# A change to a kernel

A Trainium2 kernel in raw Bass for eight cores. Each change is traced through the code before it is run; then its result is given, and at the end why.

## The inputs

From the reference program:

~~~python
D_MODEL = 1024
BATCH = 8
SEQ = 4096
DEPTH = 1
MLA_HEADS = 8
MLA_NOPE_DIM = 64
MLA_ROPE_DIM = 32
MLA_V_DIM = 64
MLA_Q_RANK = 384
MLA_KV_RANK = 256
MLA_QK_DIM = MLA_NOPE_DIM + MLA_ROPE_DIM
RET_HEADS = 4
RET_QK_DIM = 64
RET_V_DIM = 128
CHUNK = 128
Q_BLOCK = 128
MLA_WIDTH = MLA_HEADS * MLA_V_DIM
RET_WIDTH = RET_HEADS * RET_V_DIM
D_MIX = MLA_WIDTH + RET_WIDTH
IN_SPLITS = (MLA_Q_RANK, MLA_KV_RANK, MLA_ROPE_DIM,
             RET_HEADS * RET_QK_DIM, RET_HEADS * RET_QK_DIM, RET_WIDTH, RET_WIDTH)
IN_COLS = sum(IN_SPLITS)
D_FF = ((8 * D_MODEL + 3 * 256 - 1) // (3 * 256)) * 256
ROPE_BASE = 10000.0
EPS = 1e-6
kernel_name = "hybrid_mla_retention_sandwich_adaln"
def setup_inputs(seed: int = 0) -> dict:
    key = jax.random.key(seed)
    ks = jax.random.split(key, 24)
    L = DEPTH
    nrm = lambda k, shape, fan_in: jax.random.normal(k, shape, jnp.float32) * fan_in ** -0.5
    gain = lambda k, n: 1.0 + 0.05 * jax.random.normal(k, (L, n), jnp.float32)
    return {
        "x": jax.random.normal(ks[0], (BATCH, SEQ, D_MODEL), jnp.float32),
        "c": jax.random.normal(ks[1], (BATCH, D_MODEL), jnp.float32),
        "positions": (jax.random.randint(ks[2], (BATCH, 1), 0, 512, jnp.int32)
                      + jnp.arange(SEQ, dtype=jnp.int32)[None, :]),
        "w_ada": 0.5 * nrm(ks[3], (L, D_MODEL, 6 * D_MODEL), D_MODEL),
        "b_ada": 0.01 * jax.random.normal(ks[4], (L, 6 * D_MODEL), jnp.float32),
        "pre_norm_mix": gain(ks[5], D_MODEL),
        "w_in": nrm(ks[6], (L, D_MODEL, IN_COLS), D_MODEL),
        "q_a_norm": gain(ks[7], MLA_Q_RANK),
        "w_q_b": nrm(ks[8], (L, MLA_Q_RANK, MLA_HEADS * MLA_QK_DIM), MLA_Q_RANK),
        "kv_a_norm": gain(ks[9], MLA_KV_RANK),
        "w_kv_b": nrm(ks[10], (L, MLA_KV_RANK, MLA_HEADS * (MLA_NOPE_DIM + MLA_V_DIM)), MLA_KV_RANK),
        "mla_out_norm": gain(ks[11], MLA_WIDTH),
        "ret_gn_gain": gain(ks[12], RET_WIDTH),
        "w_out": nrm(ks[13], (L, D_MIX, D_MODEL), D_MIX),
        "post_norm_mix": gain(ks[14], D_MODEL),
        "pre_norm_ffn": gain(ks[15], D_MODEL),
        "w_gate": nrm(ks[16], (L, D_MODEL, D_FF), D_MODEL),
        "w_up": nrm(ks[17], (L, D_MODEL, D_FF), D_MODEL),
        "w_down": nrm(ks[18], (L, D_FF, D_MODEL), D_FF),
        "post_norm_ffn": gain(ks[19], D_MODEL),
    }
~~~

## The kernel

This version passes the check below. Parts that the changes do not touch are left out, as marked.

~~~python
import contextlib
import numpy as np
import concourse.bass as bass
import concourse.mybir as mybir
from concourse.bass_utils import run_bass_kernel_spmd
F32 = mybir.dt.float32
BF16 = mybir.dt.bfloat16
I32 = mybir.dt.int32
AF = mybir.ActivationFunctionType
ALU = mybir.AluOpType
T = 4096
D = 1024
# ... lines 13 to 16 left out
EPS = 1e-6
# ... lines 18 to 28 left out
R2 = R1 + 5632
R3 = R2 + 4096
R4 = R3 + 24576
R6 = R4 + 8064
# ... lines 33 to 35 left out
R8 = R7 + 12288
R9 = R8 + 16384
R10 = R9 + 8192
GROUPS = [(0, 384), (384, 288), (672, 512), (1184, 512), (1696, 512)]
# ... lines 40 to 45 stand in the diff
_o = 0
for _nm, _n in (("gpre1", 8), ("gpre2", 8), ("qg", 3), ("kvg", 2), ("og", 8), ("bada", 48), ("dec", 2), ("epw", 4), ("invr", 1), ("invt", 48)):
# ... lines 48 to 54 left out
    def tick(self, *event, by=1):
        self.count += by
        self.at[event] = self.count
        return self.sem, by
# ... lines 59 to 68 left out
    def wait_ge(self, signal, *event):
        if self.counting:
            return
        v = signal.at[event]
        if v > self.passed.get(id(signal), 0):
            self.passed[id(signal)] = v
            self.e.wait_ge(signal.sem, v)
class Names:
    pass
def bcast(v, dims):
    return bass.AP(v.tensor, v.offset, [list(v.ap[0])] + [list(d) for d in dims])
def on_act(p):
    k = p[0]
    if k == "z":
        return p[3] == 0
    if k == "t":
        return p[2] % 2 == 1
# ... lines 86 to 92 stand in the diff
class Plan:
    def __init__(self):
        self.seat = {}
        self.users = {}
        self.turn = {}
# ... lines 98 to 101 left out
        self.items, rest = stage_b(self)
# ... lines 103 to 112 left out
    def score_events(self):
# ... lines 114 to 116 left out
        self.last_item = {}
        self.w_loads = {}
        left = {8 * si + h: 4 * s + 4 for si, s in enumerate(ORDER) for h in range(8)}
        for k, (si, units, now) in enumerate(self.items):
# ... lines 121 to 130 left out
        for i, (key, si) in enumerate(W_AT.items()):
            self.w_loads.setdefault(self.first_item[si] + 4, []).append(key)
        k6 = self.first_item[6]
        self.x6_load = {k6 + 4: [0, 1], k6 + 9: [2], k6 + 12: [3]}
# ... lines 135 to 140 stand in the diff
                if p[0] == "op" and p[3:] == (1, 3):
                    self.pool_at.setdefault(k + 2, []).append(p)
                elif p[0] == "yst":
                    self.pool_at.setdefault(k + (si < 6), []).append(p)
                elif p[0] == "fin":
# ... lines 146 to 153 stand in the diff
    def row_uses(self):
        at = []
        for i, st in enumerate(self.steps):
# ... lines 157 to 173 left out
        self.turn[ring] = i + 1
# ... lines 175 to 181 left out
    for c2 in range(4):
        P.sit(("t", 0, c2), X, "x")
    for sb in range(NSB):
# ... lines 185 to 227 left out
def bridge(P):
    lst = [("k", 0, t) for t in range(3)] + [("rk", 7), ("o", 6, 3), ("rq", 7), ("ck", 7), ("cqa", 7), ("cqb", 7)]
# ... lines 230 to 235 left out
    return lst
def out_pieces(si):
    lst = [("yst", si), ("yg", si, 0), ("yg", si, 1), ("yt", si, 0), ("yt", si, 1)]
    for j in range(4):
        for hf in range(2):
            lst += [("op", si, j, hf, q) for q in range(4)]
            if hf == 0 and j > 0:
                lst.append(("fin", si, j - 1))
            if hf == 0 and j + 2 < 4:
                lst.append(("yg", si, j + 2))
            if hf == 1 and j + 2 < 4:
# ... lines 247 to 256 stand in the diff
    units = []
    for h in range(8):
# ... lines 259 to 264 left out
def stage_b(P):
    items = []
# ... lines 267 to 306 stand in the diff
            elif si < NSB - 1:
                if jj in (4, 6, 8, 10):
                    now = [("x2", si + 1, (jj - 4) // 2)]
                if jj in (13, 14, 15, 16):
                    now = [("h2", si + 1, jj - 13)]
            steps.append(("f", si, jj, now))
        for j in range(4):
            for hf in range(2):
                now = []
                if si == 0:
                    if hf == 0:
                        now = [("x2", 1, j)]
                    elif j == 3:
                        now = [("h2", 1, c2) for c2 in range(4)]
# ... lines 321 to 323 left out
    for si, u, now in items:
# ... lines 325 to 327 left out
    for st in steps:
# ... lines 329 to 343 left out
def make_tiles(nc, m):
    def sb(name, off, cols, dt=F32):
        return nc.alloc_sbuf_tensor_at(name, [128, cols], dt, offset=BASE + off)[:, :]
# ... lines 347 to 358 left out
    m.a2 = sb("a2v", 1472, 8)
    m.sh2 = sb("sh2v", 1536, 8)
# ... lines 361 to 363 left out
    m.lst = ring("lst", 1920, 4, 16)
# ... lines 365 to 367 left out
    m.rd = ring("rd", 2688, 4, 16)
    m.yst = ring("yst", 2944, 2, 32)
    m.yag = ring("yag", 3200, 2, 16)
    m.ss = ring("ss", 3328, 2, 16)
    m.sv = ring("sv", 3456, 2, 16)
# ... lines 373 to 436 left out
    m.lat += [sb(f"lat{3 + i}", R8 + 8192 + 2048 * i, 1024, BF16) for i in range(4)]
    m.Q = ring("Q", R8, 2, 8 * 512, BF16)
    m.PT = ring("PT", R9, NPT, 1024, BF16)
# ... lines 440 to 446 stand in the diff
    m.yT = ring("yT", R1, 2, 1024, BF16)
    m.ygb = [sb("ygb0", R1 + 4096, 512, BF16), sb("ygb1", R4 + 6144, 512, BF16)]
# ... lines 449 to 465 left out
    m.h2T = [sb("h2T0", VZ + 8 * VROW, 4096, BF16), sb("h2T1", R1 + 28672, 4096, BF16)]
# ... lines 467 to 470 left out
    m.jk2 = sb("jk2", R5 + 10240, 512, BF16)
# ... lines 472 to 475 left out
class Signals:
    def __init__(self, ctx, nc):
# ... lines 478 to 483 left out
        self.made = sig("made")
        self.act_took = sig("act_took")
        self.dve_took = sig("dve_took")
        self.act_did = sig("act_did")
        self.dve_did = sig("dve_did")
        self.pool_did = sig("pool_did")
        self.scores = sig("scores")
# ... lines 491 to 493 left out
        self.normed = sig("normed")
# ... lines 495 to 526 left out
        self.s_x1 = sigs("s_x1", 2)
        self.l_xg = sigs("l_xg", 2)
# ... lines 529 to 534 stand in the diff
    if old is None:
        return
    if old[0] == "scores":
        pe.wait_ge(S.exps, len(P.items) - 1)
    elif old[0] == "sums":
        pe.wait_ge(S.normed, 63)
    else:
        pe.wait_ge(took(S, old), *old)
def pe_program(pe, m, S, P, dr):
    ps, pb = m.ps, m.pb
# ... lines 545 to 553 left out
    def turn(lst):
        x = None
        for out, i in lst:
            x = pe.e.transpose(out=out, in_=i, identity=m.identb)
        return x
    def tokens(sb, c2):
        b = bank_of(("t", sb, c2))
        pe.wait_ge(S.dve_did, "xn", sb, 3)
        turn([(pb[b][:, q * 512 + j * 128:q * 512 + (j + 1) * 128], m.xn[:, j * D + (c2 * 2 + q) * 128:j * D + (c2 * 2 + q + 1) * 128])
              for q in range(2) for j in range(4)]).then_inc(*S.made.tick("t", sb, c2))
    def z(sb, j, g):
        b = bank_of(("z", sb, j, g))
        pe.wait_ge(S.dve_took, "t", sb, 2)
        pe.wait_ge(S.act_took, "t", sb, 3)
# ... lines 568 to 575 left out
    def piece(p):
# ... lines 577 to 579 left out
        elif k in ("rk", "rq"):
# ... lines 581 to 655 left out
        elif k == "k":
            pr, t = p[1:]
# ... lines 658 to 662 left out
            else:
                pe.wait_ge(took(S, ("ck", 7)), "ck", 7)
                ck = m.ckT
            chain(ps[b], [(m.Wk[:, c * 512 + pr * 128:c * 512 + (pr + 1) * 128], ck[:, c * 512:(c + 1) * 512]) for c in range(2)]).then_inc(*S.made.tick(*p))
        elif k in ("qr", "qn"):
# ... lines 668 to 670 left out
            col = 512 + p[3] * 256 + p[2] * 128 if k == "qr" else p[2] * 128
            chain(ps[b], [(m.Wq[:, c * 1024 + col:c * 1024 + col + 128], cq[:, c * 512:(c + 1) * 512]) for c in range(3)]).then_inc(*S.made.tick(*p))
        elif k == "yt":
            si, j = p[1:]
            n = 4 * si + j
# ... lines 676 to 682 stand in the diff
            n = 4 * si + j
            key = ("op", si, j, hf, 3)
            if q == 0:
                bank_of(key)
                pe.wait_ge(S.dve_took, "yt", si, j)
# ... lines 688 to 693 left out
        elif k == "h2":
            si, c2 = p[1:]
# ... lines 696 to 699 left out
    def latent_q(si):
        cq = m.cqT[(0, 1)[si % 2 == 0]]
        if si == 0:
            pe.wait_ge(S.act_took, "cqa", 6)
# ... lines 704 to 710 left out
    for ch in range(4):
        pe.wait_ge(S.dve_did, "wab", ch)
        pe.wait_ge(S.act_did, "wab", ch)
# ... lines 714 to 717 left out
    for c2 in range(4):
        piece(("t", 0, c2))
    for sb, i, j, g, pieces in P.slots:
# ... lines 721 to 723 left out
    for p in P.bridge:
        piece(p)
# ... lines 726 to 728 left out
    for k in range(len(pend) + LOOK):
        if k < len(pend):
            si, units, now = pend[k]
            s = ORDER[si]
            if k == 0:
                pe.wait_ge(S.dve_took, "qn", 0, 3)
# ... lines 735 to 741 stand in the diff
                    pe.wait_ge(S.act_took, "k", 0, 7)
                    pe.wait_ge(S.dve_took, "k", 3, 7)
            if k >= 2:
                pe.wait_ge(S.exps, k - 2)
            else:
                for old in P.before_scores[2 * k:2 * k + 2]:
                    pe.wait_ge(took(S, old), *old)
            for b, u in enumerate(units):
                for h, kb, o, c0 in u:
                    t = kb // 4
                    if si == 0:
# ... lines 753 to 759 stand in the diff
            x.then_inc(*S.scores.tick(k))
        if k >= LOOK:
# ... lines 762 to 767 left out
            if i == 0:
                pe.wait_ge(S.act_took, "v", 6, 3)
# ... lines 770 to 772 left out
            for b, u in enumerate(units):
                for h, kb, o, c0 in u:
# ... lines 775 to 778 left out
                    if n not in begun:
                        if n >= 2:
                            pe.wait_ge(S.normed, n - 2)
                        else:
                            old = P.before_acc[n]
                            pe.wait_ge(took(S, old), *old)
# ... lines 785 to 789 left out
                    ended[n] = ended.get(n, 0) + 1
                    if ended[n] == 4 * s + 4:
                        x.then_inc(*S.weighed.tick(n))
        if k < len(pend):
            for p in pend[k][2]:
                piece(p)
    for st in P.steps:
        si = st[1]
        h2T = m.h2T[si % 2]
        if st[0] == "f":
            jj, now = st[2:]
# ... lines 801 to 807 stand in the diff
                if si == 0:
                    pe.wait_ge(S.l_w[(nm, g_)], 0)
                chain(ps[b], [(W[:, c * n * 128 + q_ * 128:c * n * 128 + (q_ + 1) * 128], h2T[:, c * 512:(c + 1) * 512]) for c in range(8)]).then_inc(
                    *S.made.tick(*key))
        else:
            j, hf, now = st[2:]
# ... lines 814 to 827 left out
def act_program(a, m, S, P, dr):
    ps, pb = m.ps, m.pb
    def run(out, in_, func, **kw):
        return a.e.activation(out=out, in_=in_, func=func, **kw)
    def squares(sb, j):
# ... lines 833 to 838 left out
        run(m.xn[:, j * D:(j + 1) * D], m.xt[n % 3], AF.Square, scale=1.0 / 32.0, accum_out=m.xst[n % 3][:, 0:1]).then_inc(*S.act_did.tick("sq", sb, j))
    def empty_tokens(sb, c2):
        b = P.seat[("t", sb, c2)][0]
        a.wait_ge(S.made, "t", sb, c2)
# ... lines 843 to 847 left out
        x.then_inc(*S.act_took.tick("t", sb, c2))
    def z_first(sb, j, g):
        b = P.seat[("z", sb, j, g)][0]
        n = 4 * sb + j
        if g in (0, 1):
# ... lines 853 to 856 left out
            if n >= 1:
                a.wait_ge(S.act_did, "zq", (n - 1) // 4, (n - 1) % 4, g)
            run(m.jk[g], ps[b][:, 0:w], AF.Square, scale=w ** -0.5, accum_out=m.lst[n % 4][:, g:g + 1]).then_inc(*S.act_did.tick("zq", sb, j, g))
        elif g == 4:
# ... lines 861 to 863 left out
            run(m.th[n % 2], ps[b], AF.Tanh, scale=0.5).then_inc(*S.act_did.tick("th", sb, j))
    def z_second(sb, j, g):
        if g == 1:
            b = P.seat[("z", sb, j, 0)][0]
            n = 4 * sb + j
            a.wait_ge(S.pool_did, "lst", sb, j)
            if n >= 6:
                a.wait_ge(S.made, "cqb", (n - 6) // 4)
# ... lines 872 to 877 stand in the diff
        if k == "t":
            empty_tokens(p[1], p[2])
        elif k == "rk":
            a.wait_ge(S.made, *p)
            run(m.rkT, pb[b], AF.Copy).then_inc(*S.act_took.tick(*p))
        elif k == "ck":
            a.wait_ge(S.made, *p)
            if p[1] > 0:
                a.wait_ge(S.s_ck, p[1] - 1)
            run(m.ckT, pb[b], AF.Copy).then_inc(*S.act_took.tick(*p))
        elif k == "v":
            sb, j = p[1:]
            a.wait_ge(S.made, *p)
            a.wait_ge(S.pool_did, "ones", sb)
            run(bcast(m.Vt[sb][:, j * 528:j * 528 + 1], [[66, 8], [1, 64]]), ps[b].rearrange("p (h v) -> p h v", h=8), AF.Copy).then_inc(*S.act_took.tick(*p))
        elif k == "cqa":
            sb = p[1]
            a.wait_ge(S.made, *p)
            if 0 < sb < 6:
                a.wait_ge(S.s_cq, sb - 1)
            run(m.cqT[1 if sb == 6 else 0][:, 0:1024], pb[b], AF.Copy).then_inc(*S.act_took.tick(*p))
        elif k == "op":
            i = 8 * p[1] + 2 * p[2] + p[3]
# ... lines 901 to 906 stand in the diff
            keys_room(a, S, t)
            for e in range(2):
# ... lines 909 to 914 stand in the diff
        a.wait_ge(S.dve_did, "gs", n)
        if n >= 2:
            a.wait_ge(S.s_yg[n % 2], n - 2)
        for h in range(4):
            x = run(m.yn[n % 2][:, h * 128:(h + 1) * 128], ps[b][:, h * 128:(h + 1) * 128], AF.Identity, scale=m.gs[n % 2][:, h:h + 1],
                    bias=m.gs[n % 2][:, 4 + h:5 + h])
        x.then_inc(*S.act_took.tick("o", sb, j))
    def cast(ch):
# ... lines 923 to 927 left out
        x.then_inc(*S.act_did.tick("wab", ch))
    a.wait_ge(S.l_cT, 0)
    run(m.scb, m.cT, AF.Silu).then_inc(*S.act_did.tick("scb"))
# ... lines 931 to 940 left out
    run(m.Ct, m.kk2, AF.Sin).then_inc(*S.act_did.tick("sint"))
# ... lines 942 to 947 left out
    run(m.fN, m.kk1[:, 0:512], AF.Sin, scale=-1.0).then_inc(*S.act_did.tick("sinf"))
    cast(3)
    squares(0, 3)
    for c2 in (1, 3):
        empty_tokens(0, c2)
    late = []
    for sb, i, j, g, pieces in P.slots:
# ... lines 955 to 972 left out
    for k, (si, units, now) in enumerate(P.items):
        a.wait_ge(S.scores, k)
        run(m.PT[k % NPT], m.pp[k % 2], AF.Exp, scale=SCALE).then_inc(*S.exps.tick(k))
# ... lines 976 to 980 left out
    for st in P.steps:
        si = st[1]
        if st[0] == "f":
            jj, now = st[2:]
# ... lines 985 to 989 left out
            run(m.sgt[n % 2], ps[b], AF.Silu).then_inc(*S.act_took.tick("g", si, jj))
        else:
            j, hf, now = st[2:]
# ... lines 993 to 997 left out
            if 2 * n + hf > 0:
# ... lines 999 to 1005 stand in the diff
                a.wait_ge(S.l_xf[P.xf[("x2",) + p[1:]] % 2], "x2", p[1], p[2])
                if p[2] == 0:
                    a.wait_ge(S.made, "h2", p[1] - 1, 3)
                if n >= 6:
                    a.wait_ge(S.dve_did, "xn2", (n - 2) // 4, (n - 2) % 4)
                run(m.xn2[:, p[2] * D:(p[2] + 1) * D], m.xf[P.xf[("x2",) + p[1:]] % 2], AF.Square, scale=1.0 / 32.0,
                    accum_out=m.xst2[n % 2][:, 0:1]).then_inc(*S.act_did.tick("x2", p[1], p[2]))
def first_squares(a, m, S, j):
# ... lines 1014 to 1018 left out
    a.e.activation(out=m.xn2[:, j * D:(j + 1) * D], in_=m.x6[j % 2], func=AF.Square, scale=1.0 / 32.0, accum_out=m.xst2[j % 2][:, 0:1]).then_inc(
# ... lines 1020 to 1026 left out
def dve_program(v, m, S, P, dr):
    ps, pb = m.ps, m.pb
    def tt(out, x, y, op):
        return v.e.tensor_tensor(out=out, in0=x, in1=y, op=op)
    def ts(out, x, s1, op0, s2=None, op1=None):
        if s2 is None:
            return v.e.tensor_scalar(out=out, in0=x, scalar1=s1, scalar2=None, op0=op0)
        return v.e.tensor_scalar(out=out, in0=x, scalar1=s1, scalar2=s2, op0=op0, op1=op1)
# ... lines 1035 to 1038 left out
    def own(x, *event):
        x.then_inc(*S.dve_did.tick(*event))
        v.wait_ge(S.dve_did, *event)
# ... lines 1042 to 1122 left out
        sb, j = n // 4, n % 4
# ... lines 1124 to 1138 left out
        sb, j = n // 4, n % 4
# ... lines 1140 to 1146 left out
    def piece(p):
# ... lines 1148 to 1188 left out
        elif k == "s":
# ... lines 1190 to 1194 left out
            tt(m.scm[n % 2], ps[P.seat[p][0]], m.Dm, ALU.mult).then_inc(*S.dve_took.tick(*p))
# ... lines 1196 to 1206 left out
        elif k == "ada":
# ... lines 1208 to 1211 left out
            if vec in (3, 4):
# ... lines 1213 to 1215 left out
                if vec == 4:
                    v.wait_ge(S.dve_took, *p)
                    stt(dv, dv, 1.0, sm("gpre2", hf * 4, 4), ALU.add, ALU.mult).then_inc(*S.dve_did.tick("a2", hf))
            else:
                v.wait_ge(S.l_bb, p[1])
                tt(m.bb, ps[b], m.bb, ALU.add).then_inc(*S.dve_took.tick(*p))
        elif k == "k" and not on_act(p):
            pr, t = p[1:]
            v.wait_ge(S.made, *p)
            keys_room(v, S, t)
            for e in range(2):
                h = pr * 2 + e
                x = cp(m.KT[t][0:64, h * 512:(h + 1) * 512], ps[P.seat[p][0]][e * 64:(e + 1) * 64, :])
            x.then_inc(*S.dve_took.tick(*p))
        elif k == "qr":
# ... lines 1231 to 1235 left out
            if si == 0 and sw == 0 and q4 == 0:
                v.wait_ge(S.made, "t", 7, 3)
# ... lines 1238 to 1244 stand in the diff
                v.wait_ge(S.made, "z", 6, 3, 4)
            if si >= 2:
                v.wait_ge(S.scores, P.last_item[si - 2])
            for e in range(2):
# ... lines 1249 to 1257 stand in the diff
            own(x, "yst", si)
            for j in range(4):
                x = v.e.bn_aggr(out=ag[:, j * 2:(j + 1) * 2], in_=st[:, j * 6:(j + 1) * 6])
            own(x, "yag", si)
            av = ag[:, 0:8].rearrange("p (h t) -> p t h", t=2)
            own(tt(ss[:, 0:4], av[:, 0], av[:, 0], ALU.mult), "ss", si, 0)
            if si >= 2:
                v.wait_ge(S.pool_did, "sv", si - 2)
            stt(ss[:, 0:4], ss[:, 0:4], EPS, av[:, 1], ALU.add, ALU.add).then_inc(*S.dve_did.tick("ss", si))
        elif k == "yg":
            si, j = p[1:]
            n = 4 * si + j
            v.wait_ge(S.pool_did, "sv", si)
            v.wait_ge(S.l_yg[n % 2], n)
            if n >= 2:
                v.wait_ge(S.made, "yt", (n - 2) // 4, (n - 2) % 4)
            ts(m.ygb[n % 2], m.yg[n % 2], m.sv[si % 2][:, j:j + 1], ALU.mult).then_inc(*S.dve_did.tick("ygb", n))
        elif k == "yt":
# ... lines 1276 to 1280 left out
            cp(m.yT[n % 2], pb[P.seat[p][0]]).then_inc(*S.dve_took.tick(*p))
        elif k == "op":
# ... lines 1283 to 1287 left out
            if on_act(p):
                v.wait_ge(S.act_took, *p)
# ... lines 1290 to 1297 left out
            if hf == 1:
                if n >= 3:
                    v.wait_ge(S.pool_did, "bag", n - 3)
                own(v.e.bn_aggr(out=m.bag[n % 3][:, 0:2], in_=m.bst[n % 3][:, 0:12]), "bg", n)
                stt(m.bag[n % 3][:, 2:3], m.bag[n % 3][:, 0:1], m.bag[n % 3][:, 0:1], m.bag[n % 3][:, 1:2], ALU.mult, ALU.add).then_inc(
                    *S.dve_did.tick("bag", n))
        elif k == "fin":
# ... lines 1305 to 1307 left out
            if n == 0:
                v.wait_ge(S.pool_did, "G1b", 1)
# ... lines 1310 to 1316 stand in the diff
            if si == 0:
                v.wait_ge(S.dve_did, "a2", 1)
                v.wait_ge(S.weighed, 47)
            for q in range(2):
                c = c2 * 2 + q
                x = ts(m.h2T[si % 2][:, c * 512:(c + 1) * 512], pb[b][:, q * 512:(q + 1) * 512], m.a2[:, c:c + 1], ALU.mult, m.sh2[:, c:c + 1], ALU.add)
            x.then_inc(*S.dve_took.tick(*p))
    def scale2(si, j, src):
        n = 4 * si + j
        v.wait_ge(S.pool_did, "xst2", si, j)
        ts(m.xn2[:, j * D:(j + 1) * D], src, m.xst2[n % 2][:, 1:2], ALU.mult).then_inc(*S.dve_did.tick("xn2", si, j))
# ... lines 1328 to 1345 left out
    v.wait_ge(S.act_did, "sint")
# ... lines 1347 to 1356 left out
    v.wait_ge(S.act_did, "sinf")
    for c2 in (0, 2):
        empty_tokens(0, c2)
    late = []
    for sb, i, j, g, pieces in P.slots:
# ... lines 1362 to 1369 left out
        for p in pieces:
            piece(p)
            if p[0] == "o":
                own_norm(4 * p[1] + p[2])
        if sb < 7 and i - 1 in SQ:
            scale_tokens(sb + 1, SQ.index(i - 1))
    z_second(*late.pop())
    for p in P.bridge:
        piece(p)
        if p[0] == "o":
# ... lines 1380 to 1407 stand in the diff
        si = st[1]
        if st[0] == "f":
            jj, now = st[2:]
            n = si * NJ + jj
            b = P.seat[("up", si, jj)][0]
            v.wait_ge(S.act_took, "g", si, jj)
            v.wait_ge(S.made, "up", si, jj)
            tt(m.h1T[:, jj * 512:(jj + 1) * 512], ps[b], m.sgt[n % 2], ALU.mult).then_inc(*S.dve_took.tick("up", si, jj))
        else:
            j, hf, now = st[2:]
# ... lines 1418 to 1432 left out
def pool_program(g, m, S, P, dr):
    def tt(out, x, y, op):
        return g.e.tensor_tensor(out=out, in0=x, in1=y, op=op)
    def ts(out, x, s1, op0, s2, op1):
        return g.e.tensor_scalar(out=out, in0=x, scalar1=s1, scalar2=s2, op0=op0, op1=op1)
    def own(x, *event):
        x.then_inc(*S.pool_did.tick(*event))
        g.wait_ge(S.pool_did, *event)
    def sm(nm, i, n=1):
        return m.smallc[:, SM[nm] + i:SM[nm] + i + n]
    def x_stat(sb, j):
        n = 4 * sb + j
        st = m.xst[n % 3]
        g.wait_ge(S.act_did, "sq", sb, j)
        own(ts(st[:, 1:2], st[:, 0:1], EPS, ALU.add, 1.0, ALU.mult), "xs", sb, j)
        tt(st[:, 1:2], st[:, 1:2], m.mhalf[:, 0:1], ALU.pow).then_inc(*S.pool_did.tick("xst", sb, j))
# ... lines 1449 to 1466 left out
    def state(n):
        g.wait_ge(S.made, "o", n // 4, n % 4)
        g.wait_ge(S.dve_took, "u", n // 4, n % 4)
        g.e.tensor_copy(out=m.Sbf, in_=m.Sf).then_inc(*S.pool_did.tick("Sbf", n))
    def spread(n):
        g.wait_ge(S.dve_did, "ba", n)
        gs = m.gs[n % 2]
        bav = m.ba[n % 2][:, 0:8].rearrange("p (h t) -> p t h", t=2)
        own(tt(gs[:, 0:4], bav[:, 1], sm("epw", 0, 4), ALU.add), "g0", n)
        tt(gs[:, 0:4], gs[:, 0:4], m.mhalf, ALU.pow).then_inc(*S.pool_did.tick("gs", n))
    def gated(n):
        p = ("o", n // 4, n % 4)
        g.wait_ge(took(S, p), *p)
        g.wait_ge(S.dve_took, "z", n // 4, n % 4, 4)
        tt(m.yn[n % 2], m.yn[n % 2], m.sg[n % 6], ALU.mult).then_inc(*S.pool_did.tick("yn", n))
# ... lines 1482 to 1490 left out
    def ada_gain(i):
        ch = ADA[i]
        vec, hf = ch // 2, ch % 2
        if vec == 2:
            g.wait_ge(S.dve_took, "ada", i)
            g.wait_ge(S.l_gp, i)
            tt(m.G1b[:, hf * 512:(hf + 1) * 512], m.bb, m.gp, ALU.mult).then_inc(*S.pool_did.tick("G1b", hf))
        elif vec == 5:
            g.wait_ge(S.dve_took, "ada", i)
            g.wait_ge(S.l_gp, i)
            tt(m.gp, m.bb, m.gp, ALU.mult).then_inc(*S.pool_did.tick("g2", hf))
# ... lines 1502 to 1511 left out
    def piece(p):
        k = p[0]
        if k == "qr" and p[3] == 1:
            si, q4 = p[1:3]
            qt = m.qtA if si == 0 else m.qt
            qp = (m.qpA if si == 0 else m.qp)[q4]
            g.wait_ge(S.dve_took, *p)
            if si >= 2:
                g.wait_ge(S.l_Q[(si - 1) % 2], si - 1)
            if si == 1:
                g.wait_ge(S.dve_took, "k", 3, 7)
            tt(qp, qt[0], qt[1], ALU.add).then_inc(*S.pool_did.tick("qp", si, q4))
        elif k == "wo":
            i = p[1]
            c, hf = i // 2, i % 2
            g.wait_ge(S.l_yg[i % 2], "wo", i)
            if i == 0:
                g.wait_ge(S.pool_did, "yn", 31)
                g.wait_ge(S.made, "o", 7, 3)
# ... lines 1531 to 1539 stand in the diff
            n = 4 * p[1] + p[2]
            b = m.bag[n % 3]
            g.wait_ge(S.dve_did, "bag", n)
            g.wait_ge(S.pool_did, "sv", p[1])
            own(tt(b[:, 3:4], b[:, 2:3], m.e2[p[1] % 2][:, p[2]:p[2] + 1], ALU.add), "b3", n)
            tt(b[:, 3:4], b[:, 3:4], m.mhalf[:, 0:1], ALU.pow).then_inc(*S.pool_did.tick("bag", n))
        elif k == "fin":
            n = 4 * p[1] + p[2]
            g.wait_ge(S.l_xt3[n % 2], n)
            for hf in p[3:]:
                i = 2 * n + hf
                g.wait_ge(S.dve_did, "mg", i)
                x = m.xt3[n % 2][:, hf * 512:(hf + 1) * 512]
                tt(x, x, m.mo[i % 4], ALU.add).then_inc(*S.pool_did.tick("x1", i))
    def x2_stat(si, j):
        n = 4 * si + j
        st = m.xst2[n % 2]
        g.wait_ge(S.act_did, "x2", si, j)
        own(ts(st[:, 1:2], st[:, 0:1], EPS, ALU.add, 1.0, ALU.mult), "xs2", si, j)
        tt(st[:, 1:2], st[:, 1:2], m.mhalf[:, 0:1], ALU.pow).then_inc(*S.pool_did.tick("xst2", si, j))
# ... lines 1560 to 1575 left out
    late = []
    fresh = []
    for sb, i, j, gi, pieces in P.slots:
# ... lines 1579 to 1615 left out
    gated(26)
    vt_room(g, S, 7)
    g.e.memset(m.Vt[7].rearrange("p (k v) -> p k v", v=66)[:, :, 64:66], 1.0).then_inc(*S.pool_did.tick("ones", 7))
    for p in P.bridge:
        if p[0] == "o":
            state(27)
# ... lines 1622 to 1628 stand in the diff
            pt = m.PT[k % NPT]
            x = None
            for b, u in enumerate(units):
                dg = [o for h, kb, o, c0 in u if kb >= 4 * ORDER[si]]
                if dg:
# ... lines 1634 to 1656 stand in the diff
        load_w(w)
    for p in P.pool_rest:
        piece(p)
    for st in P.steps:
        si = st[1]
        now = st[-1]
        if st[0] == "d" and st[3] == 1:
# ... lines 1664 to 1666 left out
            g.wait_ge(S.act_did, "dq", si, j, 1)
            own(tt(s3[:, 2:3], s3[:, 0:1], s3[:, 1:2], ALU.add), "s3", n, 0)
            own(ts(s3[:, 2:3], s3[:, 2:3], EPS, ALU.add, 1.0, ALU.mult), "s3", n, 1)
            tt(s3[:, 2:3], s3[:, 2:3], m.mhalf[:, 0:1], ALU.pow).then_inc(*S.pool_did.tick("st3", si, j))
            xf = m.xf[P.xf[("out", si, j)] % 2]
            g.wait_ge(S.l_xf[P.xf[("out", si, j)] % 2], "out", si, j)
            for q in range(2):
                g.wait_ge(S.dve_took, "d", si, j, q)
                x = xf[:, q * 512:(q + 1) * 512]
                tt(x, x, m.t4[q], ALU.add).then_inc(*S.pool_did.tick("out", 2 * n + q))
# ... lines 1677 to 1713 left out
def sp_program(q, m, S, P, dr):
# ... lines 1715 to 1733 left out
    def yg_store(n):
        q.wait_ge(S.pool_did, "yn", n)
        load(dr["yg"][n * 128:(n + 1) * 128, :], m.yn[n % 2]).then_inc(*S.s_yg[n % 2].land(n))
# ... lines 1737 to 1787 left out
    def xt3_load(n):
# ... lines 1789 to 1794 left out
    def x1_store(n):
# ... lines 1796 to 1798 left out
    def wo_load(i):
        if i >= 2:
            q.wait_ge(S.pool_did, "Wo", i - 2)
        elif i == 0:
            q.wait_ge(S.made, "k", 3, 2)
            q.wait_ge(S.dve_took, "k", 3, 6)
        c, hf = i // 2, i % 2
        load(m.yg[i % 2], dr["wout"][c * 128:(c + 1) * 128, hf * 512:(hf + 1) * 512]).then_inc(*S.l_yg[i % 2].land("wo", i))
# ... lines 1807 to 1837 left out
    for sb, i, j, g, pieces in P.slots:
# ... lines 1839 to 1843 left out
        if sb in (3, 4) and i in (0, 11):
# ... lines 1845 to 1848 left out
        if sb > 0 and i == 5:
            q.wait_ge(S.act_took, "ck", sb - 1)
            load(dr["ckT"][sb - 1], m.ckT).then_inc(*S.s_ck.land(sb - 1))
        if sb > 0 and i == 9:
            q.wait_ge(S.dve_took, "cqb", sb - 1)
            q.wait_ge(S.act_took, "cqa", sb - 1)
# ... lines 1855 to 1857 left out
        if sb == 1 and 3 <= i < 19:
            if i == 3:
                q.wait_ge(S.act_did, "sinf")
# ... lines 1861 to 1870 left out
        if sb == 7:
# ... lines 1872 to 1876 left out
            for p in pieces:
                if p[0] == "qr" and p[3] == 1:
                    q_rows(0, p[2])
    yg_store(26)
# ... lines 1881 to 1884 left out
            kpe_load(t, *hs)
# ... lines 1886 to 1892 stand in the diff
            kpe_load(7)
# ... lines 1894 to 1925 stand in the diff
            xt3_load(1)
        for j in P.x6_load.get(k, []):
# ... lines 1928 to 1932 left out
    for p in P.sp_rest:
        out_moves(p, x1_store, xt3_load)
    for i_, st in enumerate(P.steps):
        si, now = st[1], st[-1]
# ... lines 1937 to 1970 left out
def out_moves(p, x1_store, xt3_load):
    n = 4 * p[1] + p[2]
    if n >= 1 and n + 1 < 32:
        xt3_load(n + 1)
    x1_store(n)
# ... lines 1976 to 1987 left out
    P = Plan()
# ... lines 1989 to 1992 left out
        m.ps = [pairs[i // 2][:, (i % 2) * 512:(i % 2 + 1) * 512] for i in range(8)]
        m.pb = [p.bitcast(BF16) for p in m.ps]
        m.pp = [pairs[i][:, :] for i in range(2)]
        make_tiles(nc, m)
        S = Signals(ctx, nc)
# ... lines 1998 to 2089 left out
~~~

## The check

Each version is built for the chip and then run in the instruction-level simulator with its race detector on. The run must end, and the outputs must be finite and agree with the reference within bounds. A version can fail by a data race, a semaphore race, a deadlock, NaN or inf, wrong values, a read of memory that it has not written, or a refusal by the build. The simulator fills memory that was never written with NaN and refuses most reads of bytes that still belong to an earlier tile.

## Change 1, to the kernel above

~~~diff
--- before.py
+++ after.py
@@ -40,6 +40,7 @@
 ADA = [6, 7, 8, 9, 4, 5, 10, 11]
 ORDER = [6, 7, 5, 4, 3, 2, 1, 0]
 LOOK = 3
+FILL = 0.42
 SQ = [0, 3, 8, 13]
 NPT = 5
 SM = {}
@@ -86,7 +87,11 @@
     if k in ("rk", "ck", "v", "cqa", "o"):
         return p[1] < 7
     if k == "k":
-        return p[1] < 2 and (p[2] + p[1]) % 2 == 1
+        return p[1] < 1 and p[2] % 2 == 1
+    if k == "qn":
+        return p[1] >= 6 and p[2] % 2 == 1
+    if k == "h2":
+        return p[1] == 0 and p[2] % 2 == 1
     if k == "op":
         return p[1] >= 5
     return k == "g"
@@ -135,6 +140,7 @@
         self.x6 = {k6 + 7: 0, k6 + 10: 1, k6 + 13: 2, k6 + 16: 3}
     def follow_up(self):
         self.pool_at = {}
+        self.dve_at = {}
         self.sp_at = {}
         for k, (si, units, now) in enumerate(self.items):
             for p in now:
@@ -146,8 +152,18 @@
                     for hf in range(2):
                         self.pool_at.setdefault(k + 2 + hf, []).append(p + (hf,))
                     self.sp_at.setdefault(k + 4, []).append(p)
-                elif p[0] == "qr" or p[0] == "wo":
-                    self.pool_at.setdefault(k + 1, []).append(p)
+                elif p[0] == "qr":
+                    self.pool_at.setdefault(k + 2, []).append(p)
+                elif p[0] == "o":
+                    n = 4 * p[1] + p[2]
+                    self.pool_at.setdefault(k + 1, []).append(("state", n))
+                    self.dve_at.setdefault(k + 2, []).append(n)
+                    self.pool_at.setdefault(k + 3, []).append(("gated", n))
+                    self.sp_at.setdefault(k + 4, []).append(("gated", n))
+                if p == ("k", 3, 6):
+                    for i in range(16):
+                        self.sp_at.setdefault(k + 2 + 3 * i, []).append(("wo", i))
+                        self.pool_at.setdefault(k + 8 + 3 * i, []).append(("wo", i))
         n = len(self.items)
         self.pool_rest = [p for k in sorted(self.pool_at) if k >= n for p in self.pool_at[k]]
         self.sp_rest = [p for k in sorted(self.sp_at) if k >= n for p in self.sp_at[k]]
@@ -247,10 +263,25 @@
                 lst.append(("yt", si, j + 2))
     lst.append(("fin", si, 3))
     return lst
-def woven(si):
-    q = q_pieces(si + 1)
-    o = out_pieces(si - 1)
-    return q[:2] + o[:1] + q[2:4] + o[1:2] + q[4:5] + o[2:3] + q[5:6] + o[3:4] + q[6:7] + o[4:5] + q[7:] + o[5:]
+def joined(lists):
+    out = []
+    for o in lists:
+        k = [p[0] for p in o].index("yt") if o and o[0][0] == "yst" else 0
+        if k and ("op", o[0][1] - 1, 3, 1, 0) in out:
+            a = out.index(("op", o[0][1] - 1, 3, 0, 0)) if ("op", o[0][1] - 1, 3, 0, 0) in out else 0
+            out[a:a] = o[:1]
+            b = out.index(("op", o[0][1] - 1, 3, 1, 0))
+            out[b:b] = o[1:k]
+            out += o[k:]
+        else:
+            out += o
+    return out
+def woven(q, o):
+    lst = []
+    while q or o:
+        lst += q[:1] + o[:1] if len(lst) > 1 else q[:2]
+        q, o = (q[1:], o[1:]) if len(lst) > 2 else (q[2:], o)
+    return lst
 def q_pieces(si):
     return [("qr", si, 0, 0), ("qr", si, 0, 1), ("qn", si, 0), ("qn", si, 1), ("qr", si, 1, 0), ("qr", si, 1, 1), ("qn", si, 2), ("qn", si, 3)]
 def heads_items(s):
@@ -267,40 +298,40 @@
     rest = []
     for si, s in enumerate(ORDER):
         its = heads_items(s)
+        n = len(its)
         if si == 0:
-            fill = [("k", p, t) for p in (1, 2) for t in range(7)]
+            fill = [("k", 1, t) for t in range(7)]
             for j in range(4):
-                fill += [("s", 7, j), ("u", 7, j), ("k", j, 7), ("o", 7, j)] + [("k", 3, t) for t in (2 * j, 2 * j + 1) if t < 7]
-            fill += [("wo", i) for i in range(6)] + q_pieces(1) + [("wo", i) for i in range(6, 16)]
+                fill += [("s", 7, j), ("u", 7, j), ("k", j, 7), ("o", 7, j)] + [("k", 2, t) for t in (2 * j, 2 * j + 1) if t < 7]
+            fill += [("k", 3, t) for t in range(7)] + q_pieces(1)
+            n = 80
+        elif si < 7:
+            fill = woven(q_pieces(si + 1), joined([rest, out_pieces(si - 1)]))
         else:
-            fill = woven(si) if si < 7 else out_pieces(6)
-        if si == 6:
-            fill += [("h2", 0, c2) for c2 in range(4)]
-        if si == 7:
-            fill, rest = fill[:12], fill[12:]
+            fill = woven([("h2", 0, c2) for c2 in range(4)], joined([rest, out_pieces(6)]))
         total = sum(COST[p[0]] for p in fill)
+        if si > 0:
+            total = min(total, FILL * n)
         done, used = 0, 0.0
         for i, u in enumerate(its):
             now = []
-            while done < len(fill) and (used < total * (i + 1) / len(its) or i == len(its) - 1):
+            while done < len(fill) and used < total * min(i + 1, n) / n - 1e-6:
                 if fill[done][0] == "yst" and i < LOOK:
                     break
                 now.append(fill[done])
                 used += COST[fill[done][0]]
                 done += 1
             items.append((si, u, now))
+        rest = fill[done:]
     return items, rest
 def stage_c(rest):
-    o = out_pieces(7)
-    a = rest.index(("op", 6, 3, 0, 0))
-    b = rest.index(("op", 6, 3, 1, 0))
-    late = rest[:a] + o[:1] + rest[a:b] + o[1:3] + rest[b:] + o[3:]
+    late = joined([rest, out_pieces(7)])
     steps = []
     for si in range(NSB):
         for jj in range(NJ):
             now = []
             if si == 0:
-                n = 7
+                n = 8
                 now, late = late[:n], late[n:]
                 if jj == NJ - 1:
                     now, late = now + late, []
@@ -440,7 +471,7 @@
     m.Cq = [sb("Cq", R5, 512), sb("Sq", R5 + 2048, 512)]
     m.qt = ring("qt", R7 + 8192, 2, 512)
     m.qp = ring("qp", R7 + 6144, 2, 512, BF16)
-    m.ym = [sb("ym0", R4, 2048, BF16), sb("ym1", R2, 2048, BF16)]
+    m.ym = [sb("ym0", R4, 2048, BF16), sb("ym1", R2, 2048, BF16), sb("ym2", R8 + 4096, 2048, BF16)]
     m.Wo = sb("Wo", R3, 8 * D, BF16)
     m.xt3 = ring("xt3", R3 + 16384, 2, D)
     m.mo = ring("mo", R6, 3, 512) + [sb("mo3", R4 + 4096, 512)]
@@ -529,6 +560,8 @@
         self.l_xf = sigs("l_xf", 2)
         self.s_out = sigs("s_out", 2)
         self.l_w = {k: sig(f"l_w{k[0]}{k[1]}") for k in [(a, i) for a in "gud" for i in range(6)]}
+def ym_of(si):
+    return 2 if si == 7 else si % 2
 def took(S, p):
     return S.act_took if on_act(p) else S.dve_took
 def wait_free(pe, S, P, old):
@@ -676,7 +709,7 @@
             b = bank_of(p)
             pe.wait_ge(S.normed, 8 * si + 7)
             pe.wait_ge(S.dve_did, "ygb", n)
-            turn([(pb[b][:, c * 128:(c + 1) * 128], m.ym[si % 2][:, j * 512 + c * 128:j * 512 + (c + 1) * 128]) for c in range(4)]
+            turn([(pb[b][:, c * 128:(c + 1) * 128], m.ym[ym_of(si)][:, j * 512 + c * 128:j * 512 + (c + 1) * 128]) for c in range(4)]
                  + [(pb[b][:, (4 + c) * 128:(5 + c) * 128], m.ygb[n % 2][:, c * 128:(c + 1) * 128]) for c in range(4)]).then_inc(*S.made.tick(*p))
         elif k == "op":
             si, j, hf, q = p[1:]
@@ -735,7 +768,8 @@
                 pe.wait_ge(S.l_Q[0], 0)
                 pe.wait_ge(S.l_kpe[0], 5)
             elif pend[k - 1][0] != si:
-                pe.wait_ge(S.dve_took, "qn", si, 3)
+                pe.wait_ge(S.dve_took, "qn", si, 2)
+                pe.wait_ge(took(S, ("qn", si, 3)), "qn", si, 3)
                 pe.wait_ge(S.l_Q[si % 2], si)
                 if si == 1:
                     pe.wait_ge(S.l_kpe7, 7)
@@ -753,7 +787,7 @@
                         if h >= 2:
                             pe.wait_ge(S.l_kpe[1], 5)
                         pe.wait_ge(S.dve_took, "k", h // 2, 6 if not on_act(("k", h // 2, 6)) else 5)
-                        if h // 2 < 2:
+                        if h // 2 < 1:
                             pe.wait_ge(S.act_took, "k", h // 2, 5 if not on_act(("k", h // 2, 6)) else 6)
                     x = pe.e.matmul(ps[2 * (k % 2) + b][:, o:o + 512 - c0], lhsT=m.KT[t][0:96, h * 512 + (kb % 4) * 128:h * 512 + (kb % 4 + 1) * 128],
                                     rhs=m.Q[si % 2][0:96, h * 512 + c0:(h + 1) * 512], start=True, stop=True)
@@ -801,7 +835,8 @@
             g_, q_ = jj // 4, jj % 4
             n = 4 if g_ < 5 else 2
             if jj == 0:
-                pe.wait_ge(S.dve_took, "h2", si, 3)
+                pe.wait_ge(S.dve_took, "h2", si, 2)
+                pe.wait_ge(took(S, ("h2", si, 3)), "h2", si, 3)
             for nm, key in (("g", ("g", si, jj)), ("u", ("up", si, jj))):
                 b = bank_of(key)
                 W = m.ffw[(nm, g_)]
@@ -872,6 +907,8 @@
             run(m.cqn[n % 6], ps[b][:, 0:384], AF.Copy, scale=m.lst[n % 4][:, 2:3]).then_inc(*S.act_took.tick("z", sb, j, 0))
     def piece(p):
         k = p[0]
+        if k == "yst" and p[1] >= 5:
+            row_squares(p[1])
         if not on_act(p) or k == "z" or k == "op" and p[4] < 3:
             return
         b = P.seat[p][0]
@@ -901,6 +938,22 @@
             a.wait_ge(S.made, *p)
             a.wait_ge(S.pool_did, "x1", i - 4)
             run(m.mo[i % 4], ps[b], AF.Copy).then_inc(*S.act_took.tick(*p))
+        elif k == "qn":
+            si, pr = p[1:]
+            a.wait_ge(S.made, *p)
+            a.wait_ge(S.scores, P.last_item[si - 2])
+            for e in range(2):
+                h = pr * 2 + e
+                x = run(m.Q[si % 2][0:64, h * 512:(h + 1) * 512], ps[b][e * 64:(e + 1) * 64, :], AF.Copy)
+            x.then_inc(*S.act_took.tick(*p))
+        elif k == "h2":
+            c2 = p[2]
+            a.wait_ge(S.made, *p)
+            a.wait_ge(S.dve_did, "a2", 1)
+            for q in range(2):
+                c = c2 * 2 + q
+                x = run(m.h2T[0][:, c * 512:(c + 1) * 512], pb[b][:, q * 512:(q + 1) * 512], AF.Identity, scale=m.a2[:, c:c + 1], bias=m.sh2[:, c:c + 1])
+            x.then_inc(*S.act_took.tick(*p))
         elif k == "k":
             pr, t = p[1:]
             a.wait_ge(S.made, *p)
@@ -909,6 +962,14 @@
                 h = pr * 2 + e
                 x = run(m.KT[t][0:64, h * 512:(h + 1) * 512], ps[b][e * 64:(e + 1) * 64, :], AF.Copy)
             x.then_inc(*S.act_took.tick(*p))
+    def row_squares(si):
+        a.wait_ge(S.normed, 8 * si + 7)
+        a.wait_ge(S.pool_did, "sv", si - 2)
+        for j in range(4):
+            if si > 5 or j > 0:
+                a.wait_ge(S.act_did, "row", si if j else si - 1, j - 1 if j else 3)
+            run(m.jk2, m.ym[ym_of(si)][:, j * 512:(j + 1) * 512], AF.Square, scale=512 ** -0.5, accum_out=m.ss[si % 2][:, j:j + 1]).then_inc(
+                *S.act_did.tick("row", si, j))
     def normal(sb, j):
         n = 4 * sb + j
         b = P.seat[("o", sb, j)][0]
@@ -999,7 +1060,7 @@
                 a.wait_ge(S.act_did, "dq", (2 * n + hf - 1) // 8, (2 * n + hf - 1) % 8 // 2, 1 - hf)
             run(m.jk2, ps[b], AF.Square, scale=1.0 / 32.0, accum_out=m.st3[n % 2][:, hf:hf + 1]).then_inc(*S.act_did.tick("dq", si, j, hf))
         for p in now:
-            if p[0] == "op":
+            if p[0] in ("op", "yst"):
                 piece(p)
             if p[0] == "x2":
                 n = 4 * p[1] + p[2]
@@ -1238,7 +1299,7 @@
             if q4 == 1 or si > 1:
                 v.wait_ge(S.pool_did, "qp", si if q4 == 1 else si - 1, 1 - q4)
             tt(qt, ps[P.seat[p][0]], tab, ALU.mult).then_inc(*S.dve_took.tick(*p))
-        elif k == "qn":
+        elif k == "qn" and not on_act(p):
             si, pr = p[1:]
             v.wait_ge(S.made, *p)
             if si == 0:
@@ -1249,9 +1310,9 @@
                 h = pr * 2 + e
                 x = cp(m.Q[si % 2][0:64, h * 512:(h + 1) * 512], ps[P.seat[p][0]][e * 64:(e + 1) * 64, :])
             x.then_inc(*S.dve_took.tick(*p))
-        elif k == "yst":
+        elif k == "yst" and p[1] < 5:
             si = p[1]
-            ym, st, ag, ss = m.ym[si % 2], m.yst[si % 2], m.yag[si % 2], m.ss[si % 2]
+            ym, st, ag, ss = m.ym[ym_of(si)], m.yst[si % 2], m.yag[si % 2], m.ss[si % 2]
             v.wait_ge(S.normed, 8 * si + 7)
             for j in range(4):
                 x = v.e.bn_stats(out=st[:, j * 6:(j + 1) * 6], in_=ym[:, j * 512:(j + 1) * 512])
@@ -1310,7 +1371,7 @@
             for hf in range(2):
                 i = 2 * n + hf
                 stt(m.mo[i % 4], m.mo[i % 4], m.bag[n % 3][:, 3:4], m.G1b[:, hf * 512:(hf + 1) * 512], ALU.mult, ALU.mult).then_inc(*S.dve_did.tick("mg", i))
-        elif k == "h2":
+        elif k == "h2" and not on_act(p):
             si, c2 = p[1:]
             b = P.seat[p][0]
             v.wait_ge(S.made, *p)
@@ -1380,28 +1441,25 @@
             own_norm(27)
     gain_shift(27)
     pend = P.items
-    done = []
     for k in range(len(pend) + LOOK):
         if k >= LOOK:
             for n in P.ends[k - LOOK]:
                 si, h = n // 8, n % 8
                 o3 = ps[4 + n % 2][:, 0:260].rearrange("p (j v) -> p j v", v=65)
                 v.wait_ge(S.weighed, n)
-                if si >= 2 and h == 0:
+                if 2 <= si < 7 and h == 0:
                     v.wait_ge(S.made, "yt", si - 2, 3)
                 own(v.e.reciprocal(out=m.rd[n % 4][:, 0:4], in_=o3[:, :, 64]), "rd", n)
-                tt(m.ym[si % 2].rearrange("p (j n) -> p j n", j=4)[:, :, h * 64:(h + 1) * 64], o3[:, :, 0:64], bcast(m.rd[n % 4], [[1, 4], [0, 64]]),
+                tt(m.ym[ym_of(si)].rearrange("p (j n) -> p j n", j=4)[:, :, h * 64:(h + 1) * 64], o3[:, :, 0:64], bcast(m.rd[n % 4], [[1, 4], [0, 64]]),
                    ALU.mult).then_inc(*S.normed.tick(n))
         if k < len(pend):
-            for n in done:
+            for n in P.dve_at.get(k, []):
                 gain_shift(n)
                 normal(n)
-            done = []
             for p in pend[k][2]:
                 piece(p)
                 if p[0] == "o":
                     own_norm(4 * p[1] + p[2])
-                    done.append(4 * p[1] + p[2])
             if P.x6.get(k - 1) is not None:
                 scale2(0, P.x6[k - 1], m.x6[P.x6[k - 1] % 2])
     for st in P.steps:
@@ -1531,9 +1589,13 @@
             ts(m.Wo[:, c * D + hf * 512:c * D + (hf + 1) * 512], m.yg[i % 2], m.ogh[:, c:c + 1], ALU.mult, 0.0, ALU.add).then_inc(*S.pool_did.tick("Wo", i))
         elif k == "yst":
             si = p[1]
-            g.wait_ge(S.dve_did, "ss", si)
             if si >= 2:
                 g.wait_ge(S.dve_did, "ygb", 4 * (si - 2) + 3)
+            if si < 5:
+                g.wait_ge(S.dve_did, "ss", si)
+            else:
+                g.wait_ge(S.act_did, "row", si, 3)
+                own(ts(m.ss[si % 2][:, 0:4], m.ss[si % 2][:, 0:4], EPS, ALU.add, 1.0, ALU.mult), "se", si)
             ts(m.e2[si % 2][:, 0:4], m.ss[si % 2][:, 0:4], EPS, ALU.mult, 0.0, ALU.add)
             tt(m.sv[si % 2][:, 0:4], m.ss[si % 2][:, 0:4], m.half, ALU.pow).then_inc(*S.pool_did.tick("sv", si))
         elif k == "op" and p[3] == 1 and p[4] == 3:
@@ -1622,7 +1684,6 @@
             spread(27)
         piece(p)
     gated(27)
-    done = []
     for k, (si, units, now) in enumerate(P.items):
         if P.masks[k]:
             g.wait_ge(S.exps, k)
@@ -1634,23 +1695,21 @@
                     w = bcast(pt[:, b * 512 + dg[0]:b * 512 + dg[0] + 1], [[dg[-1] - dg[0], len(dg)], [1, 128]])
                     x = tt(w, w, bcast(m.trib, [[0, len(dg)], [1, 128]]), ALU.mult)
             x.then_inc(*S.masked.tick(k))
-        for n in done:
-            gated(n)
-        done = []
-        for p in now:
-            if p[0] == "o":
-                n = 4 * p[1] + p[2]
-                state(n)
-                spread(n)
-                done.append(n)
         for p in P.pool_at.get(k, []):
-            piece(p)
+            if p[0] == "state":
+                state(p[1])
+                spread(p[1])
+            elif p[0] == "gated":
+                gated(p[1])
+            else:
+                piece(p)
         if P.x6.get(k) is not None:
             x2_stat(0, P.x6[k])
         for w in P.w_loads.get(k, []):
             g.wait_ge(S.weighed, 8 * si - 1)
             if w[0] == "d":
-                g.wait_ge(S.dve_took, "qn", 7, 3)
+                g.wait_ge(S.made, "qn", 7, 3)
+                g.wait_ge(S.dve_took, "qn", 7, 2)
             load_w(w)
     g.wait_ge(S.weighed, 63)
     for w in (("g", 4), ("u", 4), ("d", 1), ("g", 5), ("u", 5)):
@@ -1886,7 +1945,6 @@
     yg_store(27)
     q.wait_ge(S.dve_took, "cqb", 7)
     load(dr["kpT"][:, 7 * 512:], m.kpT[0:32, :]).then_inc(*S.s_kp.land(7))
-    done = []
     for k, (si, units, now) in enumerate(P.items):
         first = k == 0 or P.items[k - 1][0] != si
         if k == 4:
@@ -1894,32 +1952,24 @@
         if first and si < 6:
             latent_load(si + 2)
         for p in P.sp_at.get(k, []):
-            out_moves(p, x1_store, xt3_load)
-        for n in done:
-            yg_store(n)
-        done = []
+            if p[0] == "gated":
+                yg_store(p[1])
+            elif p[0] == "wo":
+                wo_load(p[1])
+            else:
+                out_moves(p, x1_store, xt3_load)
         for p in now:
-            if p[0] == "o":
-                done.append(4 * p[1] + p[2])
-            elif p[0] == "qr" and p[3] == 1:
+            if p[0] == "qr" and p[3] == 1:
                 q_rows(p[1], p[2])
                 if p[2] == 1 and p[1] < 7:
                     tables(p[1] + 1)
-            elif p[0] == "wo":
-                if p[1] + 2 < 16:
-                    wo_load(p[1] + 2)
             elif p[0] == "yg":
                 n = 4 * p[1] + p[2]
                 if n + 2 < 32:
                     yg_load(n + 2)
             if si == 0 and p == ("o", 7, 3):
                 tables(1)
-                wo_load(0)
-                wo_load(1)
-        if si == 0 and k == P.last_item[0]:
-            for n in done:
-                yg_store(n)
-            done = []
+        if k == P.last_item[0]:
             yg_load(0)
             yg_load(1)
             xt3_load(0)
~~~

### Trace

1. Hunks, in order.
 - `FILL = 0.42`: budget constant for stage B.
 - `on_act`: `k` for pair 0, odd t; `qn` with si>=6 and odd; `h2` with si 0 and odd move to ScalarE.
 - `follow_up`: `dve_at`, plus delayed `state`, `gated`, `wo` and `qr` entries.
 - `joined`, `woven`: new piece order. Stage B carries `rest`; stage C takes 8 pieces per step.
 - `ym2` at R8+4096, and `ym_of`.
 - PE waits for `qn`, `h2` and `k` follow the new engines.
 - ScalarE gets `qn`, `h2`, and `row_squares` using `jk2` and `ss`.
 - VectorE drops those; `normed` uses `ym2` for si=7.
 - Pool adds EPS for si>=5, and takes `state`/`gated` from `pool_at`.
 - SP takes `yg_store` and `wo_load` from `sp_at`; `yg_load(0)` still stands at `k == P.last_item[0]`.

2. Keys on ScalarE. `return p[1] < 1 and p[2] % 2 == 1` gives (0,1), (0,3), (0,5), (0,7). PE waits `dve_took ("k", h//2, 6)`, and for `h // 2 < 1` also `act_took ("k", 0, 5)`. For t=7 it waits `act_took ("k",0,7)` and `dve_took ("k",3,7)`. Every key has a covering wait.

3. `qn` on ScalarE, si=6 and 7, pairs 1 and 3. Overwriting `Q[si%2]` needs the si-2 scores done: `a.wait_ge(S.scores, P.last_item[si - 2])`. PE waits on pair 2 through VectorE and pair 3 through ScalarE. Each engine handles its pairs in order, so pairs 0 and 1 are covered.

4. `h2` on ScalarE. VectorE had `v.wait_ge(S.weighed, 47)` and ScalarE does not. Can `h2T[0]` be written too early? The piece now belongs to si=7. PE issues it after the matmuls of n=47, and the Trainium skill's TensorE page says matmuls complete in program order. `a.wait_ge(S.made, *p)` therefore covers it. `a2` and `sh2` are read after `dve_did ("a2", 1)`; `sh2` (vec 3) precedes vec 4 in `ADA`. The operands are [128,1] fp32 scale and bias, legal for ScalarE.

5. `ym2` is 2048 bf16, 4096 bytes, on heads 4 to 7 of `Q[0]`. Block 7 reads `Q[1]`; the last reader of `Q[0]` is si=6. The first write follows `v.wait_ge(S.weighed, 56)`, later on PE than those scores. Ordered. Whether a late weight load lands there is in left-out lines.

6. `row_squares`. `Square` with scale 512^-0.5 accumulates the mean square; Pool adds EPS, matching `mean*mean + EPS + var`. Buffer `ss[si%2]` is guarded by `pool_did ("sv", si-2)`: 3, 4, 5 for si 5, 6, 7. Rows chain on `jk2`, and Pool waits row 3. `jk2` now runs during stage B; earlier users of R5+10240 are left out.

7. Pool's `qr` at k+2. VectorE's `qr(si,1,0)` waits `("qp", si, 0)` for the shared `qt`. Two `qn` pieces lie between `qr(si,0,1)` and `qr(si,1,0)`, so Pool is usually past k+2 by then. No cycle is shown from this alone.

8. `wo` on SP. `("k",3,6)` at item k puts load i at k+2+3i, load 15 at k+47, and Pool's last at k+53. `yg_load(0)` stands at `last_item[0]` and uses the same ring `m.yg`. For s=6, block 0 holds 8*(24*512+1280)/1024 = 106 items, last index 105, if the items pack fully. Load 15 therefore precedes `yg_load` only when `("k",3,6)` falls at item 58 or earlier. The fill is spread over 80 items with eight `q_pieces(1)` after it. If k costs 2 matmuls, q costs 3 and each s/u/o trio about one microsecond, the key falls near item 57. `COST` and the wait in `yg_load` are left out, so this stays possible only.

9. `woven` by hand. First trip: `q[:2]`. After that, one q and one o: q1 q2 q3 o1 q4 o2 q5 o3 q6 o4 q7 o5 q8 o6. With `rest` empty, o1 to o5 are `yst, yg, yg, yt, yt` and o6 is the first `op` quarter, after all eight q. Nothing is cut into.

10. With `rest` nonempty, o1 onward can hold `op` quarters. PE takes the bank once, `if q == 0: bank_of(key)` with key `(...,3)`, and only quarter 3 gives VectorE or ScalarE something to evacuate. The bank is held across four pieces. In the passing code the four quarters stand adjacent in `out_pieces`, and the old `woven` put all `op` after the last q.

11. Banks in stage B: scores use `2 * (k % 2) + b`, banks 0 to 3. Accumulators use `ps[4 + n % 2]`, banks 4 and 5. All fill pieces share 6 and 7.

12. Is `rest` nonempty while q or h2 pieces are still woven? The budget is `FILL * n`. The items of blocks 5, 6, 7 (s=2,1,0) are about 42, 26, 10, giving 17.6, 10.9 and 4.2. One out list has 32 `op` quarters of two matmuls. At about 0.43 each that is near 14, plus `yt` and q, near 21 per block. Block 5 then leaves several `op` quarters, and block 6 leaves most of `out_pieces(5)`. `joined([rest, ...])` and the `7` case of `ym_of` are written for this.

13. Block 6 with such a rest, alternating banks: q1 a, q2 b, q3 a, op-A quarter 0 b, q4 a, quarter 1, q5 b. Bank b's previous user is op-A, so `wait_free` does `pe.wait_ge(took(S, old), *old)` on `("op",...,3)`. Quarters 2 and 3 come later in the same PE stream. PE waits for an evacuation that needs its own later matmul.

14. A rest cut mid-group is worse. `rest = fill[done:]` cuts at any quarter. In block 7 the bank of the open group is x; `h2 0` takes the other bank, and `h2 1` takes x and waits on the unfinished group. The cut follows `used < total * ...`, with no group alignment.

15. Correction to 13: the seating lines (`sit` and its calls) are left out. Rotation over two banks is read from `self.turn[ring] = i + 1` and step 11. A separate bank for `op` would remove the cycle.

16. Weighing. The data paths close: the riskiest new memory access, `ym2`, is closed by `weighed` 56. The leading fault is PE blocking on its own open `op` group when q or h2 pieces are woven between its quarters. The second is SP's `yg_load` ahead of the last `wo_load`, which also ends in a hang if its wait covers those buffers. Both rest on left-out costs or seats. The forecast is a deadlock, with real room for a pass.

Verdict before the run: it deadlocks (chance of passing: 42 in 100).

### Result

The version deadlocked.

~~~text
DeadlockException: Deadlock detected!
simulate(): machine quiescent with 5 timeline(s) still parked — deadlock:
  Core 0: DVE waits for PE, PE waits for DVE.
  Core 0: DVE is stuck at I-20477 (EventSemaphore, just before kernel.py:1091): made (Sem100) is 518 and must be >= 519. PE I-9774 (Matmult, kernel.py:585) would add 1, but comes 3 instructions after I-9771, where PE is stuck; 493 more instructions would add to it.
  Core 0: PE is stuck at I-9771 (EventSemaphore, just before kernel.py:585): dve_took (Sem102) is 383 and must be >= 386. DVE I-20478 (TensorTensor, kernel.py:1091) would add 1, but comes 1 instruction after I-20477, where DVE is stuck; 289 more instructions would add to it.
  Core 0: ACT is stuck at I-17291 (EventSemaphore, just before kernel.py:866): scores (Sem106) is 494 and must be >= 495. PE I-9777 (Matmult, kernel.py:792) would add 1, but comes 6 instructions after I-9771, where PE is stuck; 33 more instructions would add to it.
  Core 0: SP is stuck at I-23986 (EventSemaphore, just before kernel.py:1775): pool_did (Sem105) is 450 and must be >= 451. PL I-22762 (TensorTensor, kernel.py:1493) would add 1, but comes 4 instructions after I-22758, where PL is stuck; 287 more instructions would add to it.
  Core 0: PL is stuck at I-22758 (EventSemaphore, just before kernel.py:1493): exps (Sem107) is 494 and must be >= 496. ACT I-17292 (Activation, kernel.py:866) would add 1, but comes 1 instruction after I-17291, where ACT is stuck; 33 more instructions would add to it.
~~~

## Trying a fix

Steps 12 to 14 found it. Scores 494 puts PE in block 6's pieces. PE I-9771 waits for dve_took 386, likely block 5's cut `op` group; I-9774 makes 519, which DVE needs for 384. A repair can keep quarters adjacent in `woven` and at `rest`.

~~~diff
--- before.py
+++ after.py
@@ -278,9 +278,12 @@
     return out
 def woven(q, o):
-    lst = []
+    lst, q = q[:2], q[2:]
     while q or o:
-        lst += q[:1] + o[:1] if len(lst) > 1 else q[:2]
-        q, o = (q[1:], o[1:]) if len(lst) > 2 else (q[2:], o)
+        n = 4 if o and o[0][0] == "op" else 1
+        lst += q[:1] + o[:n]
+        q, o = q[1:], o[n:]
     return lst
+def must_stay(lst):
+    return lst[0][0] == "op" and lst[0][4] > 0 or any(p[0] in ("qr", "qn", "h2") for p in lst)
 def q_pieces(si):
     return [("qr", si, 0, 0), ("qr", si, 0, 1), ("qn", si, 0), ("qn", si, 1), ("qr", si, 1, 0), ("qr", si, 1, 1), ("qn", si, 2), ("qn", si, 3)]
@@ -316,5 +319,5 @@
         for i, u in enumerate(its):
             now = []
-            while done < len(fill) and used < total * min(i + 1, n) / n - 1e-6:
+            while done < len(fill) and (used < total * min(i + 1, n) / n - 1e-6 or i == len(its) - 1 and must_stay(fill[done:])):
                 if fill[done][0] == "yst" and i < LOOK:
                     break
~~~

No piece that takes a bank now stands between an `op` group's quarters in stage B, and every `rest` starts on a whole group. The last item of a block may gain pieces, and the guard keeps `qn` and `h2` inside their block. The run had passed `yg_load(0)`, so that risk is gone. Blocks 6 and 7, `jk2`, `ym2` and stage C's longer list are still untested and could hide a race or another cycle. Chance of passing: 62 in 100.

The patched version passed the check.

The pass confirms that keeping `op` quarters adjacent and cutting `rest` only between groups ends the hang; the patched version was not run on a chip. It cures the fault, gives up the piece-by-piece weave of `op` quarters, and lets a block's last item exceed its `FILL` budget. "every `rest` starts on a whole group": it may be empty or begin with a piece that is not an `op`. The `qr`, `qn`, `h2` guard rests on left-out `COST` and was not tested alone.

## Why change 1 failed

The rule that decides comes from the code: PE meets its waits in order, and an `op` bank is handed on only after the evacuation that quarter 3 allows. A piece that draws that bank must therefore not stand on PE's queue between quarter 0 and quarter 3.

Before the change the lines were protected by order. `out_pieces` lists the four quarters side by side, and the old `woven` dealt every `op` after the last `q` piece. In block 7 the cut `fill[:12]` had no `q` or `h2` piece behind it. Stage C, before and after the patch, takes a fixed number of pieces per step and may part a group; the seating that decides whether this is safe is left out. A chip would hang too, since these are real semaphore waits.

The trace in hindsight. The forecast of a deadlock was right. Steps 10, 13 and 14 decided it: a bank held across four pieces, and a rest cut at any quarter.

False: step 1, that `k` of pair 0 with odd t moves to ScalarE. The old `on_act` already put it there; the change takes pair 1 with even t off ScalarE. Step 12's item counts hold: 8*(4*s*512+1280)/1024 gives 42, 26 and 10 for s=2, 1 and 0. Its piece costs were guesses, `COST` being left out.

Steps 13 and 14 rested on unprinted seating, as step 15 said. The hang came at the second item of block 6, which points to a group cut at the end of block 5, step 14's case met one block earlier, rather than to step 13's group opened inside the weave. Step 8's doubt, `yg_load` ahead of the last `wo_load`, is settled for the simulator: the patched version keeps those lines. Step 7's doubt also closes: the patched version keeps the `k + 2` rule for `qr`.

To carry over. When a reordering interleaves lists whose pieces form groups holding a PSUM bank from first to last piece, check that no piece wanting the bank of an open group can fall inside that group, including one cut by a budget and carried into the next block.
